# A change to a kernel

A Trainium2 kernel in raw Bass. Each change is traced through the code before it is run; then its result is given, and at the end why.

## The inputs

From the reference program:

~~~python
D_MODEL = 1024
BATCH = 1
SEQ = 256
DEPTH = 1
CHUNK = 64
EPS = 1e-6
LRU_WIDTH = D_MODEL
LRU_HEADS = 8
LRU_HEAD_DIM = LRU_WIDTH // LRU_HEADS
LRU_CONV = 4
LRU_C = 8.0
CONV_WIDTH = D_MODEL
CONV_GROUPS = 8
CONV_K = 3
N_BRANCHES = 2
IN_COLS = 2 * LRU_WIDTH + 3 * CONV_WIDTH + N_BRANCHES * D_MODEL
PEER_HEADS = 8
PEER_NKEYS = 128
PEER_N = PEER_NKEYS * PEER_NKEYS
PEER_DKEY = 256
PEER_HALF = PEER_DKEY // 2
PEER_TOPK = 16
PEER_BLOCK = 128
DEPTH_2 = 2
N_MIXERS = 4
ROPE_THETA = 500000.0
Q_BLOCK = 128
LN_EPS = 1e-5
RMS_EPS = 1e-6
MAX_POS_OFFSET = 4096
DIFF_HEADS = 8
DIFF_HEAD_DIM = 64
FOX_HEADS = 16
FOX_HEAD_DIM = 64
MLA_HEADS = 16
MLA_NOPE = 64
MLA_ROPE = 32
MLA_V = 64
MLA_Q_RANK = 384
MLA_KV_RANK = 256
MOBA_HEADS = 16
MOBA_HEAD_DIM = 64
MOBA_BLOCK = 256
MOBA_TOPK = 3
MOBA_Q_CHUNK = 32
PARTIAL_ROT = 64 // 4
D_FF = 2816
CONV_WIDTH_2 = 3
DEEPNORM_ALPHA = (2 * DEPTH_2) ** 0.25
DEEPNORM_BETA = (8 * DEPTH_2) ** -0.25
_drawn_inputs = setup_inputs
def setup_inputs(seed=0):
    out = dict(first_inputs(seed))
    for name, value in second_inputs(seed + 1).items():
        if name != "x":
            out[name + "_2"] = value
    return out
def setup_inputs(seed=0):
    import zlib
    import numpy as np
    out = dict(_drawn_inputs(seed))
    spreads = {}
    factors = {'b_a': 37.703,
     'b_x': 25.341,
     'diff_lambda_q2_2': 8.0,
     'diff_lambda_k2_2': 8.0,
     'diff_subln_g_2': 86.277,
     'ffn_conv_b_2': 8.0,
     'diff_lambda_q1_2': 64.0,
     'diff_lambda_k1_2': 8.0}
    for name, (base, spread) in spreads.items():
        noise = np.random.default_rng([zlib.crc32(name.encode()), seed]).standard_normal(out[name].shape)
        drawn = base * np.exp(spread * noise) if base else spread * noise
        out[name] = __import__('jax').numpy.asarray(drawn.astype(out[name].dtype))
    for name, factor in factors.items():
        out[name] = (out[name] * factor).astype(out[name].dtype)
    return out
~~~

## The kernel

This version passes the check below. Parts that the changes do not touch are left out, as marked.

~~~python
import math
from contextlib import ExitStack
import numpy as np
import concourse.bass as bass
from concourse import mybir
F32 = mybir.dt.float32
F32R = mybir.dt.float32r
I32 = mybir.dt.int32
U32 = mybir.dt.uint32
ALU = mybir.AluOpType
ACT = mybir.ActivationFunctionType
AX = mybir.AxisListType
SEQ, D = 256, 1024
PARTS = 128
TB = SEQ // PARTS
KC = D // PARTS
HALF = 512
# ... lines 18 to 20 left out
D_FF = 2816
FF_CHUNKS = D_FF // PARTS
# ... lines 23 to 31 left out
IDENT, PERM, IOTA, FREQ, HSEL = 0, 128, 256, 384, 385
# ... lines 33 to 46 left out
        self.it, self.per = None, 0
    def enter(self, it, per, rounds_before=0):
        self.it, self.per = it, per
# ... lines 50 to 53 left out
        self.base, self.n, self.it = self.start + rounds * self.per, 0, None
# ... lines 55 to 63 left out
    def link(self, ins):
        self.step(ins)
        self.wait()
# ... lines 67 to 70 left out
RING = 4
def start_of(phase):
    count = 0
# ... lines 74 to 78 left out
class Piece:
    def __init__(self, phase, k, it=0, per=0):
        assert per % RING == 0 or isinstance(it, int)
        self.n = (start_of(phase) if phase else 0) + k
        self.it, self.per = it, per
        if isinstance(it, int):
            self.n, self.it, self.per = self.n + it * per, 0, 0
    @property
    def slot(self):
        return self.n % RING
    @property
    def before(self):
        return self.n // RING if isinstance(self.it, int) else self.it * (self.per // RING) + self.n // RING
    @property
    def count(self):
        return self.n // RING + 1 if isinstance(self.it, int) else self.it * (self.per // RING) + (self.n // RING + 1)
    @property
    def held(self):
        return HELD.get(self.n) if isinstance(self.it, int) else None
    @property
    def passed_by(self):
        return sum(1 for n in HELD if n < self.n and n % RING == self.slot)
    @property
    def free(self):
        return self.before - self.passed_by
    @property
    def done(self):
        return self.count - self.passed_by
    @property
    def loads(self):
        return 16 * self.count if isinstance(self.it, int) else self.it * (16 * self.per // RING) + 16 * (self.n // RING + 1)
    def later(self, k):
        p = Piece(None, 0)
        p.n, p.it, p.per = self.n + k, self.it, self.per
        return p
# ... lines 114 to 119 left out
def piece_u(j, it=0):
    return Piece("expert", j if j < 3 else 2 * j - 2, it, 8)
def piece_v(j, it=0):
    return Piece("expert", 2 * j + 3, it, 8) if j < LATE - 3 else Piece("expert", j + LATE, it, 4)
def piece_gate(l, n, it=0):
    return Piece(f"ffn{l}", 3 * n - 1 if n else 0, it, 12)
def piece_up(l, n, it=0):
    return Piece(f"ffn{l}", 3 * n if n else 1, it, 12)
def piece_out(l, n, it=0):
# ... lines 129 to 137 left out
def build(nc, x, w_mix, w_gate, w_out, w_query, keys, u_tab, v_tab, diff_qk, diff_v, diff_out,
# ... lines 139 to 141 left out
    with ctx:
# ... lines 143 to 147 left out
        high = sb("high", [PARTS, RING * D], F32R)
        low = sb("low", [PARTS, RING * D], F32R)
        h_tok = sb("h_tok", [PARTS, TB * D])
        x_parts = sb("x_parts", [PARTS, 2 * KC * SEQ], F32R)
        xh, xl = x_parts[:, 0:KC * SEQ], x_parts[:, KC * SEQ:]
# ... lines 153 to 170 left out
        with ExitStack() as over_arena:
# ... lines 172 to 174 left out
            late_high, late_low = (over(f"late_{part}", HOLD * D) for part in ("high", "low"))
# ... lines 176 to 178 left out
            held_high, held_low = (over(f"held_{part}", HOLD * D) for part in ("high", "low"))
        with ExitStack() as over_arena:
            def over(name, n, dt=F32R):
                return over_arena.enter_context(nc.sbuf_tensor(name, [PARTS, n], dt))
            over("below_merged", 4096, F32)
            merged_h, merged_l = (over(f"merged_{part}", KC * SEQ) for part in ("h", "l"))
        arena = sb("arena", [PARTS, ARENA])
# ... lines 186 to 198 stand in the diff
        def cols(t, p, lo=0, n=D):
            return t[:, p.slot * D + lo:p.slot * D + lo + n]
        def w_high(p, lo=0, n=D):
            if p.held is None:
                return cols(high, p, lo, n)
            where, i = p.held
            return {"late": late_high, "held": held_high}[where][:, i * D + lo:i * D + lo + n]
        def w_low(p, lo=0, n=D):
            if p.held is None:
                return cols(low, p, lo, n)
            where, i = p.held
            return {"late": late_low, "held": held_low}[where][:, i * D + lo:i * D + lo + n]
        def y_parts(n, count):
            if n < count - HOLD:
                return chunk_of(yh, n % 2), chunk_of(yl, n % 2)
            i = n - (count - HOLD)
# ... lines 215 to 219 left out
        def chunk_of(t, k):
            return t[:, k * SEQ:(k + 1) * SEQ]
# ... lines 222 to 231 left out
        def turned_part(t, n):
            return t[:, :].rearrange("p (c t) -> p c t", c=KC)[:, 4 * (n % 2):4 * (n % 2) + 4, n // 2 * PARTS:(n // 2 + 1) * PARTS]
        ident = consts[:, IDENT:IDENT + PARTS]
# ... lines 235 to 246 left out
        tmp = part(18944, TB * D)
# ... lines 248 to 267 left out
        qs = part(0, 4 * SEQ)
# ... lines 269 to 281 left out
        xf = part(13312, KC * SEQ)
# ... lines 283 to 301 left out
        gate_sum = [part(1600 + 256 * n, 256) for n in range(2)]
        up_sum = [part(2112 + 256 * n, 256) for n in range(2)]
        fbias = spare[:, 2 * FF_CHUNKS * 4:2 * FF_CHUNKS * 4 + 32]
        gate, gate_e, log_gate, gate_t2, gate_t3 = (part(14592 + 64 * n, 64) for n in range(5))
# ... lines 306 to 320 left out
        slot_loaded, slot_high, slot_low, slot_done = (
            [sem(f"slot_{what}{s}") for s in range(RING)] for what in ("loaded", "high", "low", "done"))
# ... lines 323 to 328 left out
        turned_high, xc_high, merged_high, coef_high = (
            sem(n) for n in ("turned_high", "xc_high", "merged_high", "coef_high"))
# ... lines 331 to 335 left out
        normed, turned, xT_ready = sem("normed"), sem("turned"), sem("xT_ready")
# ... lines 337 to 342 left out
        q_summed = sem("q_summed")
        q_ready, score_done, sc_ready, sc_used = (sem(n) for n in ("q_ready", "score_done", "sc_ready", "sc_used"))
# ... lines 345 to 352 left out
        xf_ready, early_done, early_gelu, early_weighed = (
            sem(n) for n in ("xf_ready", "early_done", "early_gelu", "early_weighed"))
# ... lines 355 to 367 left out
        ffn_sems = [{n: sem(f"ffn{l}_{n}") for n in ("gate_half", "up_half", "conv_ready", "silu_ready", "hid_ready", "hid_high", "hid_low")} for l in range(2)]
# ... lines 369 to 373 left out
        def opening(it):
            return isinstance(it, int) and it == 0
# ... lines 376 to 426 left out
        def _(sp):
            def load(p, src, n=D):
                if not (isinstance(p.before, int) and p.before == 0):
                    sp.wait_ge(slot_low[p.slot], p.before)
                sp.dma_start(cols(raw, p, 0, n), src).then_inc(slot_loaded[p.slot], 16)
# ... lines 432 to 440 left out
            for b in range(TB):
                sp.dma_start(h_tok[:, b * D:b * D + HALF], x[:, b, 0:HALF]).then_inc(x_loaded[b], 16)
# ... lines 443 to 448 left out
            for it, early in enumerate(EARLY_OF_ROUND):
# ... lines 450 to 461 left out
                if it == 0:
                    sp.wait_ge(h_ready, TB)
                    sp.dma_start(h_saved, h_tok[:, :]).then_inc(h_kept, 16)
# ... lines 465 to 490 left out
            def attention_weights(kind, v_src, qk_src, out_src):
                if kind == "fox":
# ... lines 493 to 495 left out
                    sp.wait_ge(slot_low[p.slot], p.before)
                    sp.dma_start(by_head[:, :, 0:16], from_head[:, :, 0:16]).then_inc(forget_loaded, 16)
                    sp.dma_start(by_head[:, :, 16:], from_head[:, :, 0:PARTS - 16]).then_inc(slot_loaded[p.slot], 16)
# ... lines 499 to 536 left out
            for n in range(2 * TB):
                sp.wait_ge(normed, 6 * 2 * TB + n + 1)
                sp.dma_start(out[:, n // 2, n % 2 * HALF:(n % 2 + 1) * HALF], h_tok[:, n * HALF:(n + 1) * HALF]).then_inc(stored, 16)
            sp.wait_ge(stored, 16 * 2 * TB)
        @block.gpsimd
        def _(pool):
# ... lines 543 to 553 left out
            pool.wait_ge(slot_high[second.slot], 1)
            pool.tensor_tensor(cols(low, second), cols(raw, second), cols(high, second).bitcast(F32), ALU.subtract).then_inc(slot_low[second.slot], 1)
# ... lines 556 to 573 left out
        def _(a):
            chain = Chain(a, act_steps)
            for b in range(TB):
                a.dma_start(h_tok[:, b * D + HALF:(b + 1) * D], x[:, b, HALF:D]).then_inc(x_loaded[b], 16)
# ... lines 578 to 591 left out
            def norm(k, k_turn, next_pieces, centred=True, gain=None):
# ... lines 593 to 595 left out
                evacuate_turned(k_turn, (0, 1), gain)
                sum_squares(k, 1, centred)
                evacuate_turned(k_turn, (2, 3), gain)
            def take_high(p, n=D):
                a.wait_ge(slot_loaded[p.slot], p.loads)
                if isinstance(p.before, int) and p.n == start_of("fox_f"):
                    a.wait_ge(forget_loaded, 16)
                if p.held is None and not (isinstance(p.before, int) and p.before == 0):
                    a.wait_ge(slot_done[p.slot], p.free)
                a.activation(w_high(p, 0, n), cols(raw, p, 0, n), ACT.Copy).then_inc(slot_high[p.slot], 1)
            def ahead(p, n=D):
                if p.n + RING < TOTAL:
                    take_high(p.later(RING), n)
            def evacuate_turned(k, quarters, gain=None):
# ... lines 610 to 620 stand in the diff
            a.activation(stats[:, 46:47], stats[:, 47:48], ACT.Square)
            for b in range(TB):
                sum_squares(0, b, False)
            take_high(Piece("mix", 0))
            a.wait_ge(params_loaded, 16)
            for n in range(4):
# ... lines 627 to 629 left out
                for c in (2 * n, 2 * n + 1):
                    ins = a.activation(chunk_of(xh, c), bank(4 + n, c % 2 * SEQ, SEQ), ACT.Copy, scale=params[:, c * NP + G1:c * NP + G1 + 1])
# ... lines 632 to 639 left out
            def merged_high_part(c):
                a.wait_ge(merged_ready, c + 1)
                a.activation(at(merged_h, c * SEQ, SEQ), at(arena, M_OUT + c * SEQ, SEQ), ACT.Copy).then_inc(merged_high, 1)
            def mix_round(c, last=False):
                later = not opening(c)
                piece = [Piece("mix", g, c, 8) for g in range(8)]
# ... lines 646 to 650 left out
                a.activation(vb_sb, bank(1, 0, SEQ), ACT.Copy).then_inc(vb_ready, 1)
                a.wait_ge(xc_ready, c + 1)
                if later:
                    a.wait_ge(slot_done[3], piece[7].later(-8).count)
                a.activation(chunk_of(yh, 0), xc, ACT.Copy).then_inc(xc_high, 1)
# ... lines 656 to 689 left out
            norm(1, 1, [Piece("query", 2), Piece("query", 3)], False, G2)
            early = 0
            for it in range(4):
                for q in range(4):
                    p = Piece("query", 4 * it + q)
# ... lines 695 to 701 stand in the diff
                if it >= 2:
                    a.wait_ge(sc_used, it - 1)
                for b in range(TB):
                    ins = a.activation(sc[it % 2][:, b * HALF:(b + 1) * HALF], bank(2 * (it % 2) + b), ACT.Copy)
                ins.then_inc(sc_ready, 1)
                for early in range(early, early + EARLY_OF_ROUND[it]):
                    a.wait_ge(early_done, early + 1)
                    a.activation(part((FIRST_NATIVE + early) * SEQ, SEQ), bank(4 + early % 4, 0, SEQ), ACT.Gelu_apprx_tanh
                                 ).then_inc(early_gelu, 1)
                early += 1
            a.wait_ge(shifted_ready, 1)
            a.activation(sel[:, 0:SEQ], sel[:, 0:SEQ], ACT.Exp).then_inc(exp_ready, 1)
            def lead_gelu(k):
                p = piece_staged(k)
                a.wait_ge(slot_done[p.slot], p.done)
# ... lines 717 to 722 left out
            a.activation(yh[:, 0:SEQ], bank(0, SEQ, SEQ), ACT.Copy).then_inc(chosen_ready, 1)
            a.activation(weight, bank(0, 0, SEQ), ACT.Copy).then_inc(chosen_ready, 1)
# ... lines 725 to 727 left out
            a.activation(yh[:, SEQ:], bank(1, 0, SEQ), ACT.Copy).then_inc(chosen_ready, 1)
# ... lines 729 to 745 left out
            for n in range(GROUPS):
# ... lines 747 to 750 left out
                a.activation(weights_of(n, 0, j_end), scattered(n)[:, :, 0:j_end], ACT.Copy).then_inc(w_written, 1)
                if n + 2 < GROUPS:
                    act_hots(n + 2)
                if n % 2 == 1:
# ... lines 755 to 758 left out
                    a.wait_ge(slot_done[p.slot], p.done)
# ... lines 760 to 769 left out
            def coef_high_part(j, it=0, first=False):
                if j < LATE:
                    a.wait_ge(coef_ready, it * 4 + (j + 1))
                if not first and j < NKEYS - HOLD:
                    p = piece_v(j - 2, it)
                    a.wait_ge(slot_done[p.slot], p.done)
                a.activation(y_parts(j, NKEYS)[0], coefficients(j, it), ACT.Copy).then_inc(coef_high, 1)
# ... lines 777 to 799 left out
            def turned_group_high(k, g):
                a.wait_ge(turned, 4 * k + g + 1)
                a.activation(xh[:, g * HALF:(g + 1) * HALF], bank(GROUP_BANKS[g]), ACT.Copy, scale=subln_column).then_inc(turned_high, 1)
            def attention(kind, s, k_turn):
                if kind == "diff":
# ... lines 805 to 810 left out
                    a.activation(ident_r, ident, ACT.Copy).then_inc(mask_high, 1)
                if kind == "fox":
# ... lines 813 to 816 left out
                    a.activation(ones_r, ones[0:32, :], ACT.Copy).then_inc(ones_high, 1)
                for k in range(2 if kind == "diff" else 1, KC):
                    ahead(Piece(f"{kind}_v", k))
                    if kind == "fox" and k == 3:
                        a.wait_ge(c16_ready, 1)
                        a.activation(c_rounded, c16, ACT.Copy).then_inc(c_high, 1)
# ... lines 823 to 828 left out
                def qk_out(it, e):
                    k_piece = Piece(f"{kind}_qk", 2 * e + 1, it, 4)
                    a.wait_ge(slot_done[k_piece.slot], k_piece.done)
                    if not opening(it):
                        a.wait_ge(s["rope_done" if kind == "diff" else "scores_done"], it * 2 + (e - 1))
                    a.activation(qk[e], bank(qk_bank(kind, it, e)), ACT.Copy).then_inc(s["qk_ready"], 1)
                def exponentials(it, e):
                    a.wait_ge(s["max_ready"], it * 2 + (e + 1))
                    for m in range(4):
                        n = keys_of(m % 2)
                        src = bank(2 * e + m // 2, m % 2 * SEQ, n) if kind == "diff" else sm[:, m * SEQ:m * SEQ + n]
# ... lines 840 to 890 left out
                def pair_of_fox(it, e, last=False):
# ... lines 892 to 903 left out
                    a.activation(chunk_of(oh, n1 - 1), bank(7, 0, SEQ), ACT.Copy).then_inc(s["o_high"], 1)
# ... lines 905 to 921 left out
                        ahead(Piece("fox_qk", n))
                    exponentials(0, 0)
                    all_pairs(a, pair_of_fox, unrolled=True)
            def ffn(l):
                s = ffn_sems[l]
# ... lines 927 to 938 stand in the diff
                        p = piece_out(l, n - 2, it)
                        a.wait_ge(slot_done[p.slot], p.done)
                    a.activation(y_parts(n, FF_CHUNKS)[0], hid[n % 2], ACT.Copy).then_inc(s["hid_high"], 1)
                def step(n, it):
                    if n + 1 < FF_CHUNKS:
                        hidden(n + 1, it, first=(opening(it) and n == 0))
# ... lines 945 to 948 left out
            norm(3, 4, [piece_up(0, 1).later(-1), piece_up(0, 1)])
            load_rows(3, 2)
            ffn(0)
            norm(4, 5, [piece_value("fox", 2)])
            load_rows(5, 2)
            attention("fox", att_sems[1], 6)
            norm(5, 6, [piece_up(1, 1).later(-1), piece_up(1, 1)])
            load_rows(7, 2)
            ffn(1)
            for b in range(TB):
# ... lines 959 to 970 stand in the diff
                    pe.matmul(bank(b, 3 * PARTS, PARTS), ident, ident, start=True, stop=True)
            def products(dst, left, right, start, stop):
                pe.matmul(dst, left[1], right[0], start=start, stop=False)
                pe.matmul(dst, left[0], right[1], start=False, stop=False)
                return pe.matmul(dst, left[0], right[0], start=False, stop=stop)
            def project_in(p, dst, opens=False):
                pe.wait_ge(slot_low[p.slot], p.count)
                for k in range(KC):
                    if opens and k % 2 == 0:
                        pe.wait_ge(xT_ready, k // 2 + 1)
                    ins = products(dst, (cols(high, p, k * PARTS, PARTS), cols(low, p, k * PARTS, PARTS)),
                                   (chunk_of(xh, k), chunk_of(xl, k)), k == 0, k == KC - 1)
                ins.then_inc(slot_done[p.slot], 1)
            both = x_parts[:, :].rearrange("p (h k t) -> p h k t", h=2, k=KC)
            def project_in_halves(p, b):
                pe.wait_ge(slot_low[p.slot], p.count)
                for k in range(KC):
                    pe.matmul(bank(b).rearrange("p (h t) -> p h t", h=2), cols(high, p, k * PARTS, PARTS), both[:, :, k, :],
# ... lines 989 to 1005 stand in the diff
                if last:
                    for half in range(2):
                        cs, dst = (half * HALF, HALF), bank(2 * t + half)
                        pe.matmul(dst, src_low[:, xs], w_high(p, *cs), start=False, stop=False)
                        pe.matmul(dst, src_high[:, xs], w_low(p, *cs), start=False, stop=False)
                        pe.matmul(dst, src_high[:, xs], w_high(p, *cs), start=False, stop=True).then_inc(tile_done[t], 1)
                    return
                for half in range(2):
                    pe.matmul(bank(2 * t + half), src_low[:, xs], w_high(p, half * HALF, HALF), start=first, stop=False)
                for half in range(2):
                    pe.matmul(bank(2 * t + half), src_high[:, xs], w_low(p, half * HALF, HALF), start=False, stop=False)
                for half in range(2):
                    ins = pe.matmul(bank(2 * t + half), src_high[:, xs], w_high(p, half * HALF, HALF), start=False, stop=stop)
                return ins
            def project_out(p, src_high, src_low, k, first, stop=False):
                for t in range(TB):
                    ins = project_tile(p, t, src_high, src_low, k, first, False, stop)
                ins.then_inc(slot_done[p.slot], 1)
# ... lines 1024 to 1035 left out
            def mix_round(c):
# ... lines 1037 to 1044 left out
                gate = Piece("mix", 7, c, 8)
                pe.wait_ge(xc_low, c + 1)
                pe.wait_ge(slot_low[gate.slot], gate.count)
                if later:
                    pe.wait_ge(ri_ready, c)
                for n in range(2):
                    ins = products(bank(5, n * SEQ, SEQ), (cols(high, gate, n * PARTS, PARTS), cols(low, gate, n * PARTS, PARTS)),
                                   (chunk_of(yh, 0), chunk_of(yl, 0)), True, True)
                ins.then_inc(slot_done[gate.slot], 1)
# ... lines 1054 to 1058 left out
                project_out(Piece("mix_out", k), merged_h, merged_l, k, k == 0)
            for t in range(TB):
                for k in range(KC - HOLD, KC):
                    if t == 1 and k == KC - 1:
                        turn(tmp, 1, (0, 1))
# ... lines 1064 to 1088 stand in the diff
                                        keysT[:, (4 * it + q) * PARTS:(4 * it + q + 1) * PARTS], start=True, stop=True)
                ins.then_inc(score_done, 1)
                if it == 0:
                    pe.wait_ge(xf_ready, 1)
                for early in range(early, early + EARLY_OF_ROUND[it]):
                    pe.wait_ge(early_loaded[early % 4], 16 * (early // 4 + 1))
                    if early >= 4:
                        pe.wait_ge(early_gelu, early - 3)
                    for k in range(KC):
                        ins = pe.matmul(bank(4 + early % 4, 0, SEQ), early_u[early % 4][:, k * PARTS:(k + 1) * PARTS],
                                        chunk_of(xf, k), start=(k == 0), stop=(k == KC - 1))
                    ins.then_inc(early_done, 1)
                early += 1
            pe.wait_ge(early_gelu, NATIVE)
# ... lines 1103 to 1149 left out
            def values_of_diff():
                p = [Piece("diff_v", k) for k in range(KC)]
                pe.wait_ge(xT_ready, 4 * 2 + 1)
# ... lines 1153 to 1157 left out
                pe.wait_ge(xT_ready, 4 * 2 + 3)
                for k in range(4):
                    project_tile(p[k], 1, xh, xl, k, k == 0, False).then_inc(slot_done[p[k].slot], 1)
                pe.wait_ge(xT_ready, 4 * 2 + 4)
                for k in range(4, KC):
                    project_out(p[k], xh, xl, k, False, k == KC - 1)
            def forget_tile(t):
                p = Piece("fox_f", 0)
                pe.wait_ge(slot_low[p.slot], p.count)
# ... lines 1167 to 1171 left out
            def values_of_fox():
# ... lines 1173 to 1175 left out
                pe.wait_ge(xT_ready, 4 * 5 + 1)
# ... lines 1177 to 1181 left out
                pe.wait_ge(xT_ready, 4 * 5 + 2)
                forget_tile(0)
                turn(h_tok, 4, (3,))
                pe.wait_ge(xT_ready, 4 * 5 + 3)
                for k in range(3):
                    if k == 2:
                        pe.wait_ge(xT_ready, 4 * 5 + 4)
                        forget_tile(1).then_inc(slot_done[Piece("fox_f", 0).slot], 1)
                    project_tile(p[k], 1, xh, xl, k, k == 0, False).then_inc(slot_done[p[k].slot], 1)
# ... lines 1191 to 1198 left out
            def attention(kind, s, k_turn):
# ... lines 1200 to 1216 left out
                def scores(it, e, opened=False):
                    src = (qkr if kind == "diff" else qk)[e]
# ... lines 1219 to 1231 left out
                def turn_group(g):
# ... lines 1233 to 1235 left out
                    else:
                        pe.wait_ge(xT_ready, 4 * k_turn + g - 1)
# ... lines 1238 to 1243 left out
                def output(k, t):
# ... lines 1245 to 1249 left out
                    else:
                        pe.wait_ge(xT_ready, 4 * k_turn + k // 2 + 1)
# ... lines 1252 to 1254 left out
                    if t == 1 and p.held is None:
                        ins.then_inc(slot_done[p.slot], 1)
# ... lines 1257 to 1350 left out
                project(0, 1, 0)
                project(0, 1, 1)
                scores(0, 0)
                all_pairs(pe, pair, unrolled=(kind == "fox"))
            def ffn(l, k_turn):
# ... lines 1356 to 1373 stand in the diff
                        project_out(piece_out(l, n, it), *y_parts(n, FF_CHUNKS), 0, first=(opening(it) and n == 0))
                    elif n > FF_CHUNKS - HOLD:
                        held_out(n - 1, 0)
                def held_out(n, t):
                    pe.wait_ge(s["hid_low"], n + 1)
                    project_tile(piece_out(l, n), t, *y_parts(n, FF_CHUNKS), 0, first=False, last=(n == FF_CHUNKS - 1))
                ffn_steps(pe, step)
                held_out(FF_CHUNKS - 1, 0)
                for n in range(FF_CHUNKS - HOLD, FF_CHUNKS):
# ... lines 1383 to 1388 left out
        def _(v):
            chain = Chain(v, dve_steps)
            link = chain.link
            def take_low(p, n=D):
                v.wait_ge(slot_high[p.slot], p.count)
                v.tensor_tensor(w_low(p, 0, n), cols(raw, p, 0, n), w_high(p, 0, n).bitcast(F32), ALU.subtract
                                ).then_inc(slot_low[p.slot], 1)
            def ahead(p, n=D):
                if p.n + RING < TOTAL:
                    take_low(p.later(RING), n)
            def low_of(dst, src, src_high):
                return v.tensor_tensor(dst, src, src_high.bitcast(F32), ALU.subtract)
            def evacuate_turned(k, quarters, gain=None):
# ... lines 1402 to 1412 stand in the diff
            def log1p_of_exp(dst, e, t):
                z, z2 = t
                link(v.tensor_scalar(z, e, 2.0, None, ALU.add))
                link(v.reciprocal(z, z))
                link(v.tensor_tensor(z, z, e, ALU.mult))
                link(v.tensor_tensor(z2, z, z, ALU.mult))
                link(v.tensor_scalar(dst, z2, 1.0 / 15.0, None, ALU.mult))
                for n in (13, 11, 9, 7, 5, 3):
                    link(v.scalar_tensor_tensor(out=dst, in0=dst, scalar=1.0 / n, in1=z2, op0=ALU.add, op1=ALU.mult))
                link(v.scalar_tensor_tensor(out=dst, in0=dst, scalar=1.0, in1=z, op0=ALU.add, op1=ALU.mult))
                link(v.tensor_scalar(dst, dst, 2.0, None, ALU.mult))
# ... lines 1424 to 1428 left out
            def scale(k, b, quarters=None):
                v.wait_ge(rstd_ready, TB * k + b + 1)
                for n in quarters or (2 * b, 2 * b + 1):
                    hs = slice(n * HALF, (n + 1) * HALF)
                    v.tensor_scalar(tmp[:, hs], h_tok[:, hs], rstd[:, b:b + 1], None, ALU.mult).then_inc(normed, 1)
# ... lines 1434 to 1484 left out
            for n in range(4):
# ... lines 1486 to 1489 left out
                ins.then_inc(xT_ready, 1)
# ... lines 1491 to 1512 left out
            def merged_low_part(c):
                v.wait_ge(merged_high, c + 1)
                low_of(at(merged_l, c * SEQ, SEQ), at(arena, M_OUT + c * SEQ, SEQ), at(merged_h, c * SEQ, SEQ)).then_inc(merged_low, 1)
            def mix_round(c, last=False):
# ... lines 1517 to 1521 left out
                piece = [Piece("mix", g, c, 8) for g in range(8)]
                v.wait_ge(slot_done[0], piece[0].count)
# ... lines 1524 to 1536 left out
                low_of(chunk_of(yl, 0), xc, chunk_of(yh, 0)).then_inc(xc_low, 1)
# ... lines 1538 to 1547 left out
                v.wait_ge(slot_done[3], piece[3].count)
# ... lines 1549 to 1580 left out
            v.tensor_reduce(lam2, pairs, AX.X, ALU.add).then_inc(lamdot_ready, 1)
# ... lines 1582 to 1599 left out
            def add_mixed(b):
                for n in (2 * b, 2 * b + 1):
                    v.wait_ge(tile_done[b], n % 2 + 1)
                    h = h_tok[:, n * HALF:(n + 1) * HALF]
# ... lines 1604 to 1608 left out
            add_mixed(1)
            evacuate_turned(1, (0,), G2)
            variance(1, 1, EPS_RMS)
            evacuate_turned(1, (1,), G2)
            scale(1, 1)
# ... lines 1614 to 1626 stand in the diff
                v.wait_ge(sc_ready, it + 1)
                for q in range(4 * it, 4 * it + 4):
                    ahead(Piece("query", q))
                tiles = [(b, q) for b in range(TB) for q in range(4)]
                def scores(b, q):
# ... lines 1632 to 1742 left out
            def sum_halves(j, it=0, first=False):
                p = piece_u(j, it)
                v.wait_ge(slot_done[p.slot], p.done)
                if not first:
                    v.wait_ge(gelu_ready, it * 4 + (j - 1))
                v.tensor_reduce(u_sum[j % 2], halves(4 + j % 4), AX.X, ALU.add).then_inc(u_summed, 1)
# ... lines 1749 to 1751 left out
            def coef_low_part(j, it=0):
                v.wait_ge(coef_high, it * 4 + (j + 1))
                y_high, y_low = y_parts(j, NKEYS)
                low_of(y_low, coefficients(j, it), y_high).then_inc(coef_low, 1)
# ... lines 1756 to 1819 left out
            def attention(kind, s, k_turn):
                v_done = 0
                if kind == "fox":
                    v.wait_ge(mask_loaded, 16)
                    ahead(Piece("fox_v", 0))
                    v.wait_ge(slot_done[Piece("fox_f", 0).slot], Piece("fox_f", 0).done)
# ... lines 1826 to 1828 left out
                    v.scalar_tensor_tensor(out=gate_e, in0=gate, scalar=-1.0, in1=gate, op0=ALU.mult, op1=ALU.max).then_inc(fz_ready, 1)
# ... lines 1830 to 1833 left out
                    v.tensor_tensor(gate, gate, log_gate, ALU.subtract).then_inc(gate_ready, 1)
# ... lines 1835 to 1856 left out
                def turned_group_low(g):
                    v.wait_ge(turned_high, 4 * k_turn + g + 1)
                    cs = slice(g * HALF, (g + 1) * HALF)
                    v.scalar_tensor_tensor(out=xl[:, cs], in0=bank(GROUP_BANKS[g]), scalar=subln_column, in1=xh[:, cs].bitcast(F32),
                                           op0=ALU.mult, op1=ALU.subtract).then_inc(xT_ready, 1)
# ... lines 1862 to 1875 left out
                def low_before(it, e):
                    n = it * 2 + e
                    v.wait_ge(s["o_high"], n)
                    low_of(chunk_of(ol, n - 1), bank(7, 0, SEQ), chunk_of(oh, n - 1)).then_inc(s["o_ready"], 1)
                def maxima(it, e):
                    v.wait_ge(s["scores_done"], it * 2 + (e + 1))
                    if kind == "diff":
                        both = ps[:, 2 * e * HALF:(2 * e + 2) * HALF].rearrange("p (m k) -> p m k", m=2)
# ... lines 1884 to 1887 left out
                    else:
                        both = ps[:, 2 * e * HALF:(2 * e + 2) * HALF].rearrange("p (m k) -> p m k", m=2)
# ... lines 1890 to 1978 left out
            def ffn(l):
                s = ffn_sems[l]
                def hidden(n, it=0):
                    e = n % 2
                    gate, up = gate_sum[e], up_sum[e]
# ... lines 1984 to 1990 stand in the diff
                                                     in1=conv[e][:, k:], op0=ALU.mult, op1=ALU.add)
                        if k == 1:
                            link(ins)
# ... lines 1994 to 2000 stand in the diff
                        ahead(piece_up(l, n, it))
                    v.wait_ge(s["hid_high"], it * 4 + (n + 1))
                    y_high, y_low = y_parts(n, FF_CHUNKS)
                    low_of(y_low, hid[e], y_high).then_inc(s["hid_low"], 1)
                    if n == FF_CHUNKS - 1:
                        ahead(piece_up(l, n, it))
                def step(n, it):
                    if n + 1 < FF_CHUNKS:
# ... lines 2009 to 2014 left out
            layer_norm(3, 4, [], [piece_up(0, 1).later(-1), piece_up(0, 1)])
# ... lines 2016 to 2018 left out
            layer_norm(5, 6, [], [piece_up(1, 1).later(-1), piece_up(1, 1)])
# ... lines 2020 to 2104 left out
~~~

## The check

Each version is built for the chip and then run in the instruction-level simulator with its race detector on. The run must end, and the outputs must be finite and agree with the reference within bounds. A version can fail by a data race, a semaphore race, a deadlock, NaN or inf, wrong values, a read of memory that it has not written, or a refusal by the build. The simulator fills memory that was never written with NaN and refuses most reads of bytes that still belong to an earlier tile.

## Change 1, to the kernel above

~~~diff
--- before.py
+++ after.py
@@ -186,13 +186,11 @@
         ps = ctx.enter_context(nc.psum_tensor("ps", [PARTS, 8 * HALF], F32))
         def bank(b, lo=0, n=HALF):
             return ps[:, b * HALF + lo:b * HALF + lo + n]
-        def by_tile_and_half(b):
-            return bank(b).rearrange("p (t h n) -> p t h n", t=TB, h=2)
+        def turned_bank(k, n):
+            return bank(n - 2 if k in (1, 4, 6) and n >= 2 else 4 + n)
         def tiles_of(t):
             return t.rearrange("p (t n) -> p t n", t=TB)
-        def half_of(b, h, n, it):
-            if isinstance(it, int) and it == 0 and n == 0:
-                return by_tile_and_half(b)[:, :, h]
+        def half_of(b, h):
             return tiles_of(bank(b, h * SEQ, SEQ))
         def halves(b):
             return bank(b).rearrange("p (h t) -> p t h", h=2)
@@ -610,11 +608,11 @@
                 for n in quarters:
                     a.wait_ge(turned, 4 * k + n + 1)
                     if gain is None:
-                        ins = a.activation(turned_part(xh, n), bank(4 + n).rearrange("p (c t) -> p c t", c=4), ACT.Copy)
+                        ins = a.activation(turned_part(xh, n), turned_bank(k, n).rearrange("p (c t) -> p c t", c=4), ACT.Copy)
                     else:
                         for i in range(4):
                             c = 4 * (n % 2) + i
-                            ins = a.activation(turned_part(xh, n)[:, i], bank(4 + n, i * PARTS, PARTS), ACT.Copy,
+                            ins = a.activation(turned_part(xh, n)[:, i], turned_bank(k, n)[:, i * PARTS:(i + 1) * PARTS], ACT.Copy,
                                                scale=params[:, c * NP + gain:c * NP + gain + 1])
                     ins.then_inc(turned_high, 1)
             a.wait_ge(pool_ready, 1)
@@ -695,7 +693,7 @@
                     a.wait_ge(slot_done[p.slot], p.done)
                     if it >= 1:
                         a.wait_ge(score_done, it)
-                    if it >= 1 or q >= 2:
+                    if it >= 1:
                         a.activation(qs[:, q * SEQ:(q + 1) * SEQ], bank(4 + q, 0, SEQ), ACT.Copy).then_inc(q_ready, 1)
                     ahead(p)
                 a.wait_ge(score_done, it + 1)
@@ -927,12 +925,12 @@
                 def hidden(n, it=0, first=False):
                     e = n % 2
                     a.wait_ge(slot_done[piece_gate(l, n, it).slot], piece_gate(l, n, it).done)
-                    a.activation(tiles_of(gate_sum[e]), half_of(4 + 2 * e, 1, n, it), ACT.Copy).then_inc(s["gate_half"], 1)
+                    a.activation(tiles_of(gate_sum[e]), half_of(4 + 2 * e, 1), ACT.Copy).then_inc(s["gate_half"], 1)
                     ahead(piece_gate(l, n, it))
                     a.wait_ge(s["conv_ready"], it * 4 + (n + 1))
                     a.activation(act[n % 2], conv[n % 2], ACT.Silu).then_inc(s["silu_ready"], 1)
                     a.wait_ge(slot_done[piece_up(l, n, it).slot], piece_up(l, n, it).done)
-                    a.activation(tiles_of(up_sum[e]), half_of(5 + 2 * e, 1, n, it), ACT.Copy).then_inc(s["up_half"], 1)
+                    a.activation(tiles_of(up_sum[e]), half_of(5 + 2 * e, 1), ACT.Copy).then_inc(s["up_half"], 1)
                     ahead(piece_up(l, n, it))
                     a.wait_ge(s["hid_ready"], it * 4 + (n + 1))
                     if not first and n < FF_CHUNKS - HOLD:
@@ -959,12 +957,12 @@
                 sum_squares(6, b, True)
         @block.tensor
         def _(pe):
-            def turn(src, norm, quarters):
+            def turn(src, norm, quarters, k_turn=0):
                 for n in quarters:
                     pe.wait_ge(normed, 2 * TB * norm + n + 1)
                     for i in range(4):
                         c = 4 * n + i
-                        ins = pe.transpose(bank(4 + n, i * PARTS, PARTS), src[:, c * PARTS:(c + 1) * PARTS], ident)
+                        ins = pe.transpose(turned_bank(k_turn, n)[:, i * PARTS:(i + 1) * PARTS], src[:, c * PARTS:(c + 1) * PARTS], ident)
                     ins.then_inc(turned, 1)
             def keep_warm(b, n):
                 for _ in range(n):
@@ -989,17 +987,30 @@
                               start=(k == 0), stop=False)
                     ins = pe.matmul(bank(b, 0, SEQ), cols(low, p, k * PARTS, PARTS), chunk_of(xh, k), start=False, stop=(k == KC - 1))
                 ins.then_inc(slot_done[p.slot], 1)
-            def project_in_tile(p, b, t, k_turn):
+            def project_high_part(p, b, t, half, k_turn):
+                pe.wait_ge(slot_high[p.slot], p.count)
+                pe.wait_ge(xT_ready, 4 * k_turn + 2 * t + half + 1)
+                ts = slice(t * PARTS, (t + 1) * PARTS)
+                dst = bank(b).rearrange("p (h t) -> p h t", h=2)[:, :, ts]
+                for k in range(4 * half, 4 * half + 4):
+                    pe.matmul(dst, cols(high, p, k * PARTS, PARTS), both[:, :, k, ts], start=(k == 0 and t == 0), stop=False)
+            def project_low(p, b):
                 pe.wait_ge(slot_low[p.slot], p.count)
-                dst = by_tile_and_half(b)[:, t]
-                ts = slice(t * PARTS, (t + 1) * PARTS)
                 for k in range(KC):
-                    if k % 4 == 0:
-                        pe.wait_ge(xT_ready, 4 * k_turn + 2 * t + k // 4 + 1)
-                    pe.matmul(dst, cols(high, p, k * PARTS, PARTS), both[:, :, k, ts], start=(k == 0), stop=False)
-                    ins = pe.matmul(dst[:, 0], cols(low, p, k * PARTS, PARTS), both[:, 0, k, ts], start=False, stop=(k == KC - 1))
-                if t == TB - 1:
-                    ins.then_inc(slot_done[p.slot], 1)
+                    ins = pe.matmul(bank(b, 0, SEQ), cols(low, p, k * PARTS, PARTS), chunk_of(xh, k), start=False, stop=(k == KC - 1))
+                ins.then_inc(slot_done[p.slot], 1)
+            def project_four(pieces, src, norm, k_turn):
+                for n, p in enumerate(pieces):
+                    project_high_part(p, 4 + n, 0, 0, k_turn)
+                for n, p in enumerate(pieces):
+                    if n == 2:
+                        turn(src, norm, (2, 3), k_turn)
+                    project_high_part(p, 4 + n, 0, 1, k_turn)
+                for n, p in enumerate(pieces):
+                    project_high_part(p, 4 + n, 1, 0, k_turn)
+                for n, p in enumerate(pieces):
+                    project_high_part(p, 4 + n, 1, 1, k_turn)
+                    project_low(p, 4 + n)
             def project_tile(p, t, src_high, src_low, k, first, last, stop=False):
                 pe.wait_ge(slot_low[p.slot], p.count)
                 xs = slice(k * SEQ + t * PARTS, k * SEQ + (t + 1) * PARTS)
@@ -1064,25 +1075,20 @@
                     pe.wait_ge(merged_low, k + 1)
                     project_tile(Piece("mix_out", k), t, merged_h, merged_l, k, False, k == KC - 1)
             keep_warm(6, 7)
-            project_in_tile(Piece("query", 0), 4, 0, 1)
-            turn(tmp, 1, (2, 3))
-            project_in_tile(Piece("query", 1), 5, 0, 1)
-            project_in_tile(Piece("query", 0), 4, 1, 1)
-            project_in_tile(Piece("query", 1), 5, 1, 1)
+            project_four([Piece("query", n) for n in range(4)], tmp, 1, 1)
             pe.wait_ge(keys_loaded, 16)
             early = 0
             for it in range(4):
-                for q in range(0 if it else 2, 4):
-                    if it >= 1:
-                        pe.wait_ge(early_gelu, early - 4 + q + 1)
+                for q in range(0 if it else 4, 4):
+                    pe.wait_ge(early_gelu, early - 4 + q + 1)
                     project_in(Piece("query", 4 * it + q), bank(4 + q, 0, SEQ))
                 if it >= 2:
                     pe.wait_ge(sc_ready, it - 1)
                 for q in range(4):
-                    if it == 0 and q < 2:
+                    if it == 0:
                         pe.wait_ge(q_summed, q + 1)
                     else:
-                        pe.wait_ge(q_ready, 4 * it + q - 1)
+                        pe.wait_ge(q_ready, 4 * it + q - 3)
                     for t in range(TB):
                         ins = pe.matmul(bank(2 * (it % 2) + t, q * PARTS, PARTS),
                                         qs[:, q * SEQ + t * PARTS:q * SEQ + (t + 1) * PARTS],
@@ -1356,18 +1362,13 @@
                 s = ffn_sems[l]
                 turn(h_tok, 3 + 2 * l, (0, 1))
                 keep_warm(6, 4)
-                project_in_tile(piece_gate(l, 0), 4, 0, k_turn)
-                turn(h_tok, 3 + 2 * l, (2, 3))
-                project_in_tile(piece_up(l, 0), 5, 0, k_turn)
-                project_in_tile(piece_gate(l, 0), 4, 1, k_turn)
-                project_in_tile(piece_up(l, 0), 5, 1, k_turn)
+                project_four([piece(l, n) for n in range(2) for piece in (piece_gate, piece_up)], h_tok, 3 + 2 * l, k_turn)
                 def gate_and_up(n, it=0):
                     project_in_halves(piece_gate(l, n, it), 4 + 2 * (n % 2))
                     project_in_halves(piece_up(l, n, it), 5 + 2 * (n % 2))
                 def step(n, it):
-                    if n + 1 < FF_CHUNKS:
-                        if not (opening(it) and n == 0):
-                            pe.wait_ge(s["hid_ready"], it * 4 + n)
+                    if n + 1 < FF_CHUNKS and not (opening(it) and n == 0):
+                        pe.wait_ge(s["hid_ready"], it * 4 + n)
                         gate_and_up(n + 1, it)
                     if n < FF_CHUNKS - HOLD:
                         pe.wait_ge(s["hid_low"], it * 4 + (n + 1))
@@ -1402,11 +1403,11 @@
                 for n in quarters:
                     v.wait_ge(turned_high, 4 * k + n + 1)
                     if gain is None:
-                        ins = low_of(turned_part(xl, n), bank(4 + n).rearrange("p (c t) -> p c t", c=4), turned_part(xh, n))
+                        ins = low_of(turned_part(xl, n), turned_bank(k, n).rearrange("p (c t) -> p c t", c=4), turned_part(xh, n))
                     else:
                         for i in range(4):
                             c = 4 * (n % 2) + i
-                            ins = v.scalar_tensor_tensor(out=turned_part(xl, n)[:, i], in0=bank(4 + n, i * PARTS, PARTS),
+                            ins = v.scalar_tensor_tensor(out=turned_part(xl, n)[:, i], in0=turned_bank(k, n)[:, i * PARTS:(i + 1) * PARTS],
                                                          scalar=params[:, c * NP + gain:c * NP + gain + 1],
                                                          in1=turned_part(xh, n)[:, i].bitcast(F32), op0=ALU.mult, op1=ALU.subtract)
                     ins.then_inc(xT_ready, 1)
@@ -1614,13 +1615,13 @@
             evacuate_turned(1, (2, 3), G2)
             for c in range(KC - 2, KC):
                 ahead(Piece("mix_out", c))
-            for q in range(2):
+            for q in range(4):
+                if q == 2:
+                    v.wait_ge(xT_ready, 8)
+                    v.tensor_tensor(xf, xh[:, :].bitcast(F32), xl[:, :].bitcast(F32), ALU.add).then_inc(xf_ready, 1)
                 p = Piece("query", q)
                 v.wait_ge(slot_done[p.slot], p.done)
-                v.tensor_reduce(tiles_of(qs[:, q * SEQ:(q + 1) * SEQ]), by_tile_and_half(4 + q).rearrange("p t h n -> p t n h"),
-                                AX.X, ALU.add).then_inc(q_summed, 1)
-            v.wait_ge(xT_ready, 8)
-            v.tensor_tensor(xf, xh[:, :].bitcast(F32), xl[:, :].bitcast(F32), ALU.add).then_inc(xf_ready, 1)
+                v.tensor_reduce(qs[:, q * SEQ:(q + 1) * SEQ], halves(4 + q), AX.X, ALU.add).then_inc(q_summed, 1)
             top4 = top1.rearrange("p (b q k) -> p b q k", b=TB, q=4)
             idx4 = idxf.rearrange("p (b q k) -> p b q k", b=TB, q=4)
             for it in range(4):
@@ -1984,7 +1985,7 @@
                     p = fpst[e]
                     v.tensor_copy(p, at(ffn_params, it * 16 + (l * FF_CHUNKS + n) * 4, 4))
                     v.wait_ge(s["gate_half"], it * 4 + (n + 1))
-                    link(v.tensor_tensor(tiles_of(gate), tiles_of(gate), half_of(4 + 2 * e, 0, n, it), ALU.add))
+                    link(v.tensor_tensor(tiles_of(gate), tiles_of(gate), half_of(4 + 2 * e, 0), ALU.add))
                     link(v.tensor_scalar(conv[e], gate, p[:, 2:3], p[:, 3:4], ALU.mult, ALU.add))
                     for k in (1, 2):
                         ins = v.scalar_tensor_tensor(out=conv[e][:, k:], in0=gate[:, :SEQ - k], scalar=p[:, 2 - k:3 - k],
@@ -1994,7 +1995,7 @@
                     ins.then_inc(s["conv_ready"], 1)
                     ahead(piece_gate(l, n, it))
                     v.wait_ge(s["up_half"], it * 4 + (n + 1))
-                    link(v.tensor_tensor(tiles_of(up), tiles_of(up), half_of(5 + 2 * e, 0, n, it), ALU.add))
+                    link(v.tensor_tensor(tiles_of(up), tiles_of(up), half_of(5 + 2 * e, 0), ALU.add))
                     v.wait_ge(s["silu_ready"], it * 4 + (n + 1))
                     v.tensor_tensor(hid[e], act[e], up, ALU.mult).then_inc(s["hid_ready"], 1)
                     if n < FF_CHUNKS - 1:
~~~

### Trace

1. The diff, hunk by hunk.
 - Helpers: `by_tile_and_half` goes. `turned_bank(k, n)` gives bank n-2 for k in (1, 4, 6) and n >= 2, else 4+n. `half_of(b, h)` always returns `tiles_of(bank(b, h * SEQ, SEQ))`.
 - ACT `evacuate_turned`: reads `turned_bank(k, n)`; semaphores `turned`, `turned_high`.
 - ACT query loop: round 0 copies no `qs`, so `q_ready` loses two increments.
 - ACT `hidden`: `half_of` loses two arguments; banks 4 to 7.
 - PE `turn`: new argument `k_turn=0`, destination from `turned_bank`.
 - PE `project_in_tile` becomes `project_high_part`, `project_low` and `project_four`; banks 4 to 7, `slot_high`, `slot_low`, `xT_ready`, `slot_done`.
 - PE query section: four pieces through `project_four`; new `q_summed` and `q_ready` counts.
 - PE `ffn`: gate 0, up 0, gate 1, up 1 through `project_four`; `step` skips `gate_and_up(1)` in the first trip.
 - DVE `evacuate_turned`: reads `turned_bank`.
 - DVE query sums: four `tensor_reduce` over `halves(4 + q)`, with `xf` made before sum 2.
 - DVE `hidden`: `half_of` arguments.

2. Turn and evacuation must agree on the bank. `turn(tmp, 1, (0, 1))` uses k_turn 0, giving banks 4 and 5; `norm(1, 1, ...)` evacuates with k=1, and for n=0, 1 that is also banks 4 and 5. `turn(src, norm, (2, 3), k_turn)` with 1, 4 or 6 gives banks 0 and 1, as do the evacuations of `norm(1, 1)`, `norm(3, 4)` and `norm(5, 6)`. `turn(h_tok, 4, (3,))` goes to bank 7, and `norm(4, 5)` reads bank 7 since 5 is outside the tuple. These agree, on the footing that `ffn` gets k_turn 4 and 6; its call is not printed.

3. Are banks 0 and 1 free when quarters 2 and 3 are turned? For the query, `turn` waits `normed` at 4*1+3 = 7, which comes from `scale(1, 1)`. On DVE that follows `add_mixed(1)`; the code for tile 0 lies in lines left out, but quarters 0 and 1 were normalized from its sums. After the transposes, the next writer of bank 0 is the score product of round 0, which waits `q_summed` 1. That increment follows `evacuate_turned(1, (2, 3), G2)` on DVE, itself behind ACT's `turned_high`. No conflict shows at this place.

4. Accumulation flags in `project_high_part`: `start=(k == 0 and t == 0)`. For t=0, k=0 the start clears the bits over the whole bank. The columns of t=1 then have clear bits, so their first product with start=False overwrites, which is the rule that the Trainium skill gives on its PSUM page. `project_low` adds to columns 0 to 255, after both tiles' high products. The arithmetic is right: `halves(4 + q)` adds columns t and 256+t.

5. Counts. Round 0 makes `q_summed` 4 and no `q_ready`. Round 1, q=0 waits `q_ready` 4-3 = 1, and round 3, q=3 waits 12, equal to 3 rounds of 4. Early products reuse banks 4 to 7 only after all four `q_summed` waits. In `ffn`, step n=0 of the opening skips chunk 1, whose sums are already in banks 6 and 7; step n=1 waits `hid_ready` 1 and writes chunk 2 to banks 4 and 5. These counts close.

6. Now the banks under `project_four`, query case, k_turn 1. Before it, PE has issued `turn(tmp, 1, (0, 1))`: quarter 0 stands in bank 4 and quarter 1 in bank 5. The first loop runs `project_high_part(p, 4 + n, 0, 0, k_turn)`:
 - n=0: waits `slot_high`, then `xT_ready` >= 4*1+0+0+1 = 5; writes bank 4.
 - n=1: waits `slot_high` of query 1, then the same `xT_ready` >= 5; writes bank 5 with start=True.
 - n=2 and 3: the same value 5; banks 6 and 7.
Value 6, the end of quarter 1's evacuation, is first waited on in the second loop (half=1). Does 5 cover bank 5? On DVE the order is `evacuate_turned(1, (0,), G2)`, `variance(1, 1, EPS_RMS)`, `evacuate_turned(1, (1,), G2)`. The first makes `xT_ready` 5. The third reads `turned_bank(1, 1)`, bank 5, and makes it 6. So value 5 leaves DVE's reads of bank 5 still ahead.

7. Could the other wait, `slot_high` of query 1, supply the order? It is raised by ACT's `take_high`, which waits on `slot_loaded`, perhaps `slot_done`, and in one named case `forget_loaded`. None of these follows DVE's bank 5 read: no `xT_ready` wait stands there. Even if the unseen call stood after ACT's copies of quarter 1, DVE's `scalar_tensor_tensor` with `in0=turned_bank(k, n)...` would remain unordered. PE queue order helps only against the earlier transposes, since the readers are other engines.

8. The removed function kept this order: piece 0 waited `xT_ready` 5 at k=0 and 6 at k=4 before piece 1 touched bank 5. The new interleaving moves the 6 behind the write to bank 5.

9. The same loop in `ffn` waits `xT_ready` 17 for l=0 (25 for l=1, with k_turn 6) and writes bank 5 while quarter 1 needs 18 (26). The query instance comes first in the program.

10. Do the waits permit progress? Pieces 2 and 3 need `slot_high` before `turn(..., (2, 3))`; ACT gets them as `next_pieces` of `norm`, whose taking stands in lines left out ahead of `evacuate_turned(k_turn, (0, 1), gain)`. `project_low` of query 2 waits on DVE's `ahead(Piece("mix_out", c))`, after its evacuation of quarters 2 and 3, which PE has already turned. No cycle shows in the printed lines.

11. Weighing: the bank 5 write against DVE's read of quarter 1 is unordered in the printed code on every schedule, with `variance` between the two DVE evacuations widening the window. The Trainium skill's PSUM page calls TensorE write with VectorE read of one bank and quadrant a collision; it could also overwrite the transpose and give wrong values. The race detector should report it before any comparison of outputs. Expected result: a data race at the first `project_four`.

Verdict before the run: it fails with a data race (chance of passing: 4 in 100).

### Result

The version failed with a data race.

~~~text
PsumBankConflict: PSUM bank conflict (core 0): PE WRITE(ps) and the earlier Activation READ(ps) both use PSUM bank 5, partitions 0-31, and nothing orders them: the earlier instruction is Activation instruction #189 and engine PE is only synchronized with Activation instructions through #185.
Prior Instruction I-1379 : ACT Activation out=[dt.float32r@x_parts_set+1792:[[4096, 128], [1, 128]]] in=[dt.float32@ps_set+2944:[[4096, 128], [1, 128]], 0, dt.float32@params_set+131:[[136, 128], [1, 1]], 0] func=ActivationFunctionType.Copy  update:S[turned_high]++1
Current Instruction I-3811 :  PE Matmult wait:S[xT_ready]>=5 out=[dt.float32@ps_set+2560:[[4096, 128], [256, 2], [1, 128]]] in=[dt.float32r@x_parts_set:[[4096, 128], [2048, 2], [1, 128]], dt.float32r@high_set+1024:[[4096, 128], [1, 128]]] start_tensor_calc=True stop_tensor_calc=False tile_size=(128, 128) tile_position=(0, 0) 
~~~

## Trying a fix

Step 6 found this: PE's `xT_ready` >= 5 write to bank 5; the message names ACT's quarter 1 read (#189, synchronized through #185). Bank 5 needs `4 * k_turn + 2`, for `ffn` also; placing it last leaves banks 6 and 7 unheld.

~~~diff
--- before.py
+++ after.py
@@ -1001,6 +1001,8 @@
                 ins.then_inc(slot_done[p.slot], 1)
             def project_four(pieces, src, norm, k_turn):
-                for n, p in enumerate(pieces):
-                    project_high_part(p, 4 + n, 0, 0, k_turn)
+                for n in (0, 2, 3, 1):
+                    if n == 1:
+                        pe.wait_ge(xT_ready, 4 * k_turn + 2)
+                    project_high_part(pieces[n], 4 + n, 0, 0, k_turn)
                 for n, p in enumerate(pieces):
                     if n == 2:
~~~

Value 6 follows DVE's read of bank 5, and DVE waits `turned_high` for that quarter, so ACT's read is ordered too; 18 and 26 do the same in `ffn`. Quarter 1 is already turned, so the wait needs nothing later from PE. Each bank keeps its own start. The remaining risk is a second fault behind the first, in banks 0 and 1 or in lines left out; the printed counts make that less likely than a pass. Chance of passing: 85 in 100.

The patched version passed the check.

The pass confirms that value 6 orders both readers of bank 5 before piece 1's write, in the simulator; the patched version was not run on a chip. It cures the fault. It gives up the piece order in the first loop: piece 1 now also stands behind the `slot_high` waits of pieces 2 and 3. The forecast's 18 and 26 rest on the `ffn` call, which is not printed.

## Why change 1 failed

The deciding rule is on the PSUM page of the Trainium skill: two engines must be ordered by bank and quadrant, whatever value the matmul's operands need. `xT_ready` answered for both operand and bank only while piece 1 came after all of piece 0's first tile, whose k=4 wait covered quarter 1. A chip could be harmed: an overlap raises `PSUM_COLLISION` and gives wrong reads, and an early write without overlap destroys the blocks of the unread transpose in columns 0 to 127 and 256 to 383. The reported pair shares no bytes, since the copy at `ps_set+2944` reads columns 384 to 511; it conflicts by bank alone.

The trace in hindsight. Steps 6 and 7 decided it, and they hold. The detector named ACT's read of bank 5 rather than the DVE read that step 6 stressed; step 7 had ACT's copies in view but could not place the `take_high` call against them, and the message settles that the last copy is unordered. Step 9's counts hold given k_turn 4 and 6, from a call that is not printed; the failing run stopped at the query instance. Steps 3 and 10 leaned on left-out lines; the patched version, which keeps banks 0 and 1 and the place of `turn`, settles the doubts about conflict and progress for the simulator.

To carry over. When a change reorders writes into PSUM banks that another engine reads, check for each bank that the waits in front of its first write cover the other engines' last reads of that bank in the same quadrants, not only the operand the matmul reads.
